# A change to a kernel

A Trainium2 kernel in Tile. Each change is traced through the code before it is run; then its result is given, and at the end why.

## The inputs

From the reference program:

~~~python
D_MODEL = 2048
BATCH = 1
SEQ = 256
DEPTH = 1
D_MIX = D_MODEL
ATTN_WIDTH = D_MIX // 2
SSM_WIDTH = D_MIX - ATTN_WIDTH
DIFF_HEAD_DIM = 64
N_DIFF_HEADS = ATTN_WIDTH // (2 * DIFF_HEAD_DIM)
SSM_GROUP = 16
N_SSM_GROUPS = SSM_WIDTH // SSM_GROUP
SSM_STATE = 64
D_FF = ((8 * D_MODEL) // 3 + 255) // 256 * 256
Q_BLOCK = 128
DT_MIN = 1e-3
DT_MAX = 1e-1
LN_EPS = 1e-5
RMS_EPS = 1e-5
DEEPNORM_ALPHA = (2 * DEPTH) ** 0.25
DEEPNORM_BETA = (8 * DEPTH) ** -0.25
FFN_RES_WEIGHT = 0.5
N_SUBLAYERS = 3
IN_COLS = 3 * ATTN_WIDTH + SSM_WIDTH
kernel_name = 'hymba_style_diffattn_s5_macaron_deepnorm_adaln'
~~~

The reference program's inputs, by name, type and shape:

~~~text
x: float32 [1, 256, 2048]
c: float32 [1, 2048]
w_cond: float32 [1, 2048, 18432]
b_cond: float32 [1, 18432]
ffn1_w1: float32 [1, 2048, 5632]
ffn1_w3: float32 [1, 2048, 5632]
ffn1_w2: float32 [1, 5632, 2048]
w_in: float32 [1, 2048, 4096]
lambda_q1: float32 [1, 64]
lambda_k1: float32 [1, 64]
lambda_q2: float32 [1, 64]
lambda_k2: float32 [1, 64]
subln_g: float32 [1, 128]
ssm_a_re: float32 [1, 64, 64]
ssm_a_im: float32 [1, 64, 64]
ssm_log_dt: float32 [1, 64]
ssm_b_re: float32 [1, 64, 64, 16]
ssm_b_im: float32 [1, 64, 64, 16]
ssm_c_re: float32 [1, 64, 16, 64]
ssm_c_im: float32 [1, 64, 16, 64]
ssm_d: float32 [1, 1024]
glu_w: float32 [1, 1024, 1024]
glu_b: float32 [1, 1024]
w_out: float32 [1, 2048, 2048]
ffn2_w1: float32 [1, 2048, 5632]
ffn2_w3: float32 [1, 2048, 5632]
ffn2_w2: float32 [1, 5632, 2048]
ln_g: float32 [1, 3, 2048]
ln_b: float32 [1, 3, 2048]
~~~

## The kernel

This version passes the check below. Parts that the changes do not touch are left out, as marked.

~~~python
import math
from contextlib import ExitStack
import numpy as np
import concourse.bass as bass
import concourse.tile as tile
from concourse import mybir
from concourse.masks import make_identity
F32 = mybir.dt.float32
F32R = mybir.dt.float32r
I32 = mybir.dt.int32
AF = mybir.ActivationFunctionType
ALU = mybir.AluOpType
AX = mybir.AxisListType
D = 2048
T = 256
F = 5632
NK = D // 128
NF = F // 128
ALPHA = 2.0 ** 0.25
EPS = 1e-5
LAMBDA_INIT = 0.8 - 0.6 * math.exp(0.0)
PIECES = ((0, 16), (16, 16), (32, 12))
NH = 8
# ... lines 24 to 37 stand in the diff
GVM = (0.57, 0.65, 0.85, 0.4)
# ... lines 39 to 48 stand in the diff
S5_AT = 17
S5_STEP = 4
X_AT = (239, 240, 244, 250)
# ... lines 52 to 58 stand in the diff
    def __init__(self, engine):
        self.engine, self.ops = engine, []
    def __getattr__(self, name):
        def call(out, *a, **k):
            n = 1
            for d in out.shape[1:]:
                n *= d
            self.ops.append((0.07 + n / 960.0, lambda: getattr(self.engine, name)(out, *a, **k)))
        return call
    def take(self):
        ops, self.ops = self.ops, []
        return ops
class Meter:
# ... lines 72 to 90 left out
class Job:
    def __init__(self, mm, src, post=None, hold=False):
        self.mm, self.src, self.hold = mm, src, hold
        self.pre, self.post, self.bg = [], [post] if post else [], []
def tile_layer(tc, A, out):
    nc = tc.nc
    V, S, PE, SP, GP = Meter(nc.vector), nc.scalar, Meter(nc.tensor), nc.sync, nc.gpsimd
    with ExitStack() as ctx:
        sb = ctx.enter_context(tc.tile_pool(name="sb", bufs=1))
        ring = ctx.enter_context(tc.tile_pool(name="ring", bufs=2))
        gvp = ctx.enter_context(tc.tile_pool(name="gvp", bufs=2))
        tmp = ctx.enter_context(tc.tile_pool(name="tmp", bufs=2))
        dram = ctx.enter_context(tc.tile_pool(name="dram", bufs=1, space=bass.MemoryType.DRAM))
        psp = ctx.enter_context(tc.tile_pool(name="psp", bufs=8, space=bass.MemoryType.PSUM))
        ctx.enter_context(tc.manual_schedule())
        def psum():
            return psp.tile([128, 512], F32, tag="ps", name="ps")
        def slab(name, dt=F32):
            return sb.tile([128, D], dt, tag="slab", name=name, bufs=NSLAB)
        def small(shape, name, bufs=2, dt=F32, tag=None):
            return tmp.tile(shape, dt, tag=tag or name, name=name, bufs=bufs)
        def w1(shape, name):
            return small(shape, name, 5, tag="w1")
        def w2(shape, name):
            return small(shape, name, 3, tag="w2")
        def cells(t):
            n = [0]
            def take(name=None, w=NG, dt=F32):
                n[0] += 1
                v = t[:, (n[0] - 1) * NG:(n[0] - 1) * NG + w]
                return v.bitcast(dt) if dt != F32 else v
            return take
        ident = sb.tile([128, 128], F32, tag="ident", name="ident")
        make_identity(nc, ident)
        mask = sb.tile([128, 384], F32, tag="mask", name="mask")
        GP.memset(mask, 0.0)
# ... lines 127 to 150 stand in the diff
        scrB = dram.tile([8, 128, D], F32, tag="scrB", name="scrB")
# ... lines 152 to 158 stand in the diff
        GS = {b: small([128, NK], f"gs{b}", 1) for b in (0, 3, 6)}
        BT = {b: small([128, NK], f"bt{b}", 1) for b in (0, 3, 6)}
        def gv_load(k):
            while gv_n["load"] < min(k, len(gv_order), gv_n["cap"]):
                n = gv_n["load"]
                (kind, blk, i), j = gv_order[n]
                if kind == "p":
                    col, half = (blk + j % 2) * NK + 4 * i + j // 4, j // 2 % 2
                else:
                    col, half = blk * NK + 8 * i + j // 2, j % 2
                if n < EARLY:
                    if n % 2 == 0:
                        st["early"] = slab("early")
# ... lines 172 to 194 stand in the diff
            ks = slice(4 * i + j0, 4 * i + j1)
# ... lines 196 to 204 stand in the diff
                V.tensor_tensor(lb, lnbT[:, sub, ks], gs, op=ALU.mult)
                V.tensor_tensor(gs, gs, lngT[:, sub, ks], op=ALU.mult)
                V.tensor_tensor(bt, bt, lb, op=ALU.add)
            if j1 == 4:
                st["ready", blk, i] = True
            if ("xT", blk, i) in st:
                modulate(blk, i, j0, j1)
        def gv_end(u, acc):
            kind, blk, i = u
            if kind == "p":
                gv_later(DP, lambda: finish(u, acc, 0, 4))
                return
            sub, P = blk // 3, {}
            def total():
                v = acc.rearrange("p (j h) -> p j h", h=2)
                P["g"] = g = small([128, 8], "gcol")
                V.tensor_tensor(g, v[:, :, 0], v[:, :, 1], op=ALU.add)
                V.scalar_tensor_tensor(out=g, in0=g, scalar=1.0, in1=bcT[:, blk, 8 * i:8 * i + 8],
                                       op0=ALU.add, op1=ALU.add)
            def turned():
                P["p"] = psum()[0:8, 0:128]
                PE.transpose(P["p"], P["g"], ident)
            def store():
                g = w1([8, 128], "grow")
                V.tensor_scalar(g, P.pop("p"), 1.0 if sub == 1 else 0.5, None, op0=ALU.mult)
                GP.dma_start(growD[sub:sub + 1, i * 1024:(i + 1) * 1024].rearrange("o (a b) -> (o a) b", b=128), g)
                if i:
                    st["ready", blk] = True
            gv_later(DL, total)
            gv_later(DL + 4, turned)
            gv_later(DL + 5, store)
        def modulate(blk, q, j0=0, j1=4):
            x = st["xT", blk, q]
# ... lines 238 to 244 stand in the diff
                hi, lo, f = kx(st["U"][0], k), kx(st["U"][1], k), w1([128, T], "uf")
                S.activation(f, x[:, (k % 4) * T:(k % 4 + 1) * T], AF.Identity, scale=GS[blk][:, k:k + 1],
                             bias=BT[blk][:, k:k + 1])
                S.copy(hi, f)
                late.append((lo, f, hi))
        late = []
        def pay_late():
            while late:
                lo, f, hi = late.pop(0)
                V.tensor_tensor(lo, f, hi.bitcast(F32), op=ALU.subtract)
        pending = []
        def gv_later(n, f):
            pending.append(f)
# ... lines 258 to 261 left out
            stream.later(n, go)
        def gv_until(*key):
            while key not in st:
                if pending:
                    pending.pop(0)()
                else:
                    gv_step()
            pay_late()
        def drain():
            if st["lim"] is None:
                return
            st["gv_credit"] = min(st["gv_credit"], 1.0) + st["gv_max"]
            while V.t < PE.t + st["lim"]:
                gv = gv_n["done"] < len(gv_order) and st["gv_credit"] >= 1.0
                s5 = bg5 and PE.t >= st["s5_at"]
                if gv and not (s5 and gv_n["done"] >= st["gv_due"](stream.done)):
                    st["gv_credit"] -= 1.0
                    gv_step()
                elif s5:
                    cost, f = bg5.pop(0)
                    if f is None:
                        st["s5_at"] = PE.t + cost * S5_WAIT
# ... lines 284 to 287 left out
        def drain_s5():
            while bg5:
                f = bg5.pop(0)[1]
# ... lines 291 to 294 left out
        def open_phase(name):
            phase.close()
            st["ph"] = phase.enter_context(tc.tile_pool(name=name, bufs=2))
        def pslab(name, dt=F32):
            return st["ph"].tile([128, D], dt, tag="pslab", name=name)
        def vexp(V, o, x, take, n=NG):
# ... lines 301 to 303 left out
            V.tensor_scalar(k, k, MAGIC, None, op0=ALU.subtract)
# ... lines 305 to 345 left out
        def cmul(V, ore, oim, ar, ai, br, bi, t1, t2, conj_im=False):
# ... lines 347 to 355 left out
        def s5_prep():
            E = Later(V)
# ... lines 358 to 361 left out
            W = {}
# ... lines 363 to 393 left out
            first = E.take()
# ... lines 395 to 417 left out
            def quarter_ops(q):
                g0 = 8 * q
                def go():
                    B = [v3(W["f"][1][:, 1280:1792], i) for i in range(4)]
# ... lines 422 to 440 left out
            def pads(b, e):
                def go():
# ... lines 443 to 446 left out
                    for r in range(2):
                        src = W["a"][ps_, r * 512:(r + 1) * 512].rearrange("p (j g h) -> p g j h", j=4, h=16)
                        S.copy(X[ps_, r, :, :, e, :], src[:, gs])
                        src = W["a"][ps_, 1024 + r * 512:1024 + (r + 1) * 512].rearrange("p (j g h) -> p g j h",
# ... lines 451 to 454 left out
            def mats(b):
                def go():
# ... lines 457 to 472 left out
                    ks = small([128, 128], "ks", 2)
# ... lines 474 to 477 left out
            def tables(hf):
                g0 = 16 * hf
                def go():
# ... lines 481 to 502 left out
                    def store():
                        d = scrB[4 * hf:4 * hf + 4, :, 1280:2048].rearrange("b p (r x) -> p b r x", r=3)
                        for r in range(3):
                            src = W["cs"][:, r * 1024:(r + 1) * 1024] if r < 2 else W["rt"][:, 0:1024]
# ... lines 507 to 522 left out
        def lam_prep():
# ... lines 524 to 534 left out
        class Stream:
# ... lines 536 to 540 left out
            def later(self, n, f):
                self.due.setdefault(self.done + n, []).append(f)
            def add(self, jobs):
                self.q += jobs
            def load_to(self, k):
                while self.ld < min(k, len(self.q), self.limit):
                    t = ring.tile([128, CH], F32, tag="raw", name="raw", bufs=RAW)
                    src = self.q[self.ld].src
                    SP.dma_start(t if len(src.shape) == 2 else t.rearrange("p (a b) -> p a b", a=src.shape[1]), src)
                    self.raws[self.ld] = t
                    self.ld += 1
            def split_to(self, k, whole=True):
                while self.sp < min(k, len(self.q), self.limit):
                    self.load_to(self.sp + 1)
                    raw = self.raws.pop(self.sp)
                    if len(self.q) - 6 <= self.sp < len(self.q) - 4:
                        x = pslab("hilo", F32R)
                        hi, lo = x[:, 0:CH], x[:, CH:2 * CH]
                    else:
                        hi = ring.tile([128, CH], F32R, tag="hi", name="hi", bufs=AHEAD)
                        lo = ring.tile([128, CH], F32R, tag="lo", name="lo", bufs=AHEAD)
                    S.copy(hi, raw)
                    self.owed.append((lo, raw, hi))
                    self.parts[self.sp] = (hi, lo)
                    self.sp += 1
                    if whole:
                        self.pay()
            def pay(self):
                while self.owed:
                    lo, raw, hi = self.owed.pop(0)
# ... lines 571 to 595 left out
        stream = Stream()
        def pairs(name):
            return [slab(name + "h", F32R) for _ in range(2)], [slab(name + "l", F32R) for _ in range(2)]
        def kx(tiles, k, t0=0, t1=T):
            return tiles[k // 8][:, (k % 8) * T + t0:(k % 8) * T + t1]
        def put(hi, lo, src, scale, bias, on_act=0):
# ... lines 602 to 619 left out
        def form_b1(p, hi, lo, AH, AL, k0, t, first, last, c0=0, c1=512):
# ... lines 621 to 636 left out
        def last_block(B, ops, db, sub):
            held = []
# ... lines 639 to 677 left out
        def ln_token(sub, t):
# ... lines 679 to 687 left out
            if sub == 2:
                gb, bb = st["gb"]
                w = 512 if t else 1024
                for c in range(0, D, w):
# ... lines 692 to 696 left out
                    SP.dma_start(out[t * 128:(t + 1) * 128, cs], Y[:, cs])
                return
            if t == 0:
                nm = small([128, 1], "nm")
                V.scalar_tensor_tensor(out=nm, in0=mv[:, 0:1], scalar=-1.0, in1=rs, op0=ALU.mult, op1=ALU.mult)
            def normalise(q):
                cs = slice(q * 512, (q + 1) * 512)
                if t == 0:
                    S.activation(Y[:, cs], Y[:, cs], AF.Identity, scale=rs, bias=nm)
                else:
                    V.tensor_scalar(Y[:, cs], Y[:, cs], mv[:, 0:1], rs, op0=ALU.subtract, op1=ALU.mult)
# ... lines 708 to 712 left out
        def load_affine(sub, new, h):
# ... lines 714 to 716 left out
            for x, n in zip(st["gb"], ("lng", "lnb")):
                SP.dma_start(x[:, cs], A[n][sub:sub + 1, cs].to_broadcast([128, 1024]))
        def turn(ks, then):
            ps = {}
            for k2 in ks:
                for t in range(2):
                    st.pop(("norm", k2 // 2, t), lambda: None)()
            for t in range(2):
                for k2 in ks:
                    if t == 0:
                        ps[k2] = psum()
                    for i in range(2):
                        PE.transpose(ps[k2][:, i * 256 + t * 128:i * 256 + (t + 1) * 128],
                                     st["Y"][t][:, (2 * k2 + i) * 128:(2 * k2 + i + 1) * 128], ident)
                    if t == 1:
                        then(k2, ps[k2])
        def turn_mod(blk):
            def then(k2, p):
                gv_until("ready", blk, k2 // 2)
                for i in range(2):
                    k = 2 * k2 + i
                    put(kx(st["U"][0], k), kx(st["U"][1], k), p[:, i * T:(i + 1) * T],
                        GS[blk][:, k:k + 1], BT[blk][:, k:k + 1], i)
            return then
        def affine(t, q, last):
            def go():
# ... lines 743 to 745 left out
                V.tensor_tensor(Y, Y, gb[:, cs], op=ALU.mult)
                def add():
                    V.tensor_tensor(Y, Y, bb[:, cs], op=ALU.add)
                    if last:
                        st.pop("gb")
                stream.later(1, add)
            return go
        def new_stats():
            st["st"] = [small([128, 8, 6], f"st{t}", 1) for t in range(2)]
        def ffn(w13, wd, blk, passes, tiles, kept):
            jobs = []
            B = {}
# ... lines 758 to 804 stand in the diff
                        for t in range(2):
                            PE.transpose(p[:, j * T + t * 128:j * T + t * 128 + 128],
                                         s[t][:, (2 * i + j) * 128:(2 * i + j + 1) * 128], ident)
# ... lines 808 to 815 stand in the diff
                        B["ps", m] = [psum(), psum()]
                    form_b(B["ps", m], hi, lo, *st["U"], 2 * kp, kp == 0, kp == 7)
                def post():
                    if m == 0:
                        B["s"] = gated(B.pop(("ps", 0)))
                    else:
                        up_post(B.pop("s"), B.pop(("ps", 1)), slot)
                return Job(mm, halves(w13[b, m, kp // 2], kp % 2), post if kp == 7 else None)
            def mk_down(pi, db, c, nch, f):
                def mm(hi, lo):
                    if c == 0:
                        B["pd"] = [psum(), (psum(), psum()) if pi == 2 and db == 3 else psum()]
                    form_b(B["pd"], hi, lo, *st["H"], c * 2, c == 0, c == nch - 1)
                def post():
                    cs = slice(db * 512, (db + 1) * 512)
                    if pi == 0 and db == 0:
                        st["Y"] = [slab("Y"), slab("Y")]
                    for t in range(2):
                        p, y = B["pd"][t], st["Y"][t][:, cs]
                        if pi == 0:
                            S.copy(y, p)
                        elif pi == 1:
# ... lines 838 to 840 left out
                src = halves(wd[db, f // 4], f // 2 % 2)
                if pi == 2 and db == 3:
                    B["n"] = nch
                    if c >= nch - (6 if blk else 4):
                        return tail(c * 2, c == 0, c == nch - 1, src, c >= nch - 4)
                return Job(mm, src, post if c == nch - 1 else None)
            def load_z(db):
                def go():
                    cs = slice(db * 512, (db + 1) * 512)
                    if db == 0:
                        gv_until("ready", blk + 2)
                        st["G"] = slab("G")
                        if blk == 0:
                            st["X"] = [slab("X"), slab("X")]
                    if blk == 0:
                        for t in range(2):
                            SP.dma_start(st["X"][t][:, cs], A["x"][t * 128:(t + 1) * 128, cs])
                    GP.dma_start(st["G"][:, cs], growD[blk // 3:blk // 3 + 1, cs].to_broadcast([128, 512]))
                return go
            def z(db):
                def go():
                    cs = slice(db * 512, (db + 1) * 512)
                    def add():
                        for t in range(2):
                            y = st["Y"][t][:, cs]
                            V.scalar_tensor_tensor(out=y, in0=st["X"][t][:, cs], scalar=ALPHA, in1=y,
                                                   op0=ALU.mult, op1=ALU.add)
                        if db == 3:
                            st.pop("X")
                    for t in range(2):
                        y = st["Y"][t][:, cs]
                        V.tensor_tensor(y, y, st["G"][:, cs], op=ALU.mult)
                    stream.later(1, add)
                return go
# ... lines 875 to 889 stand in the diff
                for s in range(max(0, min(tiles - f0, nf)), nf, 4):
                    jobs += [mk_up((f0 + s) // 4, m, kp, s) for m in range(2) for kp in range(8)]
# ... lines 892 to 897 stand in the diff
                for db in range(4):
                    for c in range(nf // 2):
                        jobs.append(mk_down(pi, db, c, nf // 2, f0 + 2 * c))
            for db in range(4):
                jobs[X_AT[db]].post.append(load_z(db))
                jobs[Z_AT[db]].post.append(z(db))
            return jobs
        def mixer():
            jobs = []
            M = {}
            def chain(*fs):
                def go(i=0):
                    if fs[i]:
                        fs[i]()
                    if i + 1 < len(fs):
                        stream.later(1, lambda: go(i + 1))
                return go
            def mk_s(t, hf):
                def mm(hi, lo):
                    if hf == 0 and t % 2 == 0:
                        M["ps", t // 2] = psum()
                    M["pt"] = p = M["ps", t // 2][:, (t % 2) * T:(t % 2 + 1) * T]
                    for k in range(8):
                        between(8 * hf + k)
                        w = hi[:, k * 128:(k + 1) * 128]
                        PE.matmul(p, w, kx(st["U"][0], 8 * hf + k), start=hf == 0 and k == 0 and t % 2 == 0,
                                  stop=False, skip_group_check=True)
                        PE.matmul(p, w, kx(st["U"][1], 8 * hf + k), start=False, stop=False, skip_group_check=True)
                    for k in range(8):
                        PE.matmul(p, lo[:, k * 128:(k + 1) * 128], kx(st["U"][0], 8 * hf + k), start=False,
                                  stop=hf == 1 and k == 7, skip_group_check=True)
                def post():
                    s = w1([128, 4, 64], "sT")
                    S.copy(s, M["pt"].rearrange("p (c i) -> p i c", i=4))
                    if t % 2:
                        M.pop(("ps", t // 2))
                    S.dma_start(sD[t * 128:(t + 1) * 128], s)
                    if t % 4 == 3:
                        h = t // 4
                        if h == 0:
                            M["U4"] = slab("U4")
# ... lines 939 to 943 left out
                return Job(mm, halves(A["win_a"][t], hf), post if hf else None)
            def mk_qk(h, which, hf):
                def mm(hi, lo):
                    if hf == 0:
                        M["ps"] = psum()
                    form_a(M["ps"][:, 0:256], hi, lo, *st["U"], 8 * hf, hf == 0, hf == 1)
                def post():
                    if h == 0:
                        M[which] = slab(which)
                    S.copy(M[which][:, h * T:(h + 1) * T], M["ps"][:, 0:256])
                return Job(mm, halves(A["win_a"][8 + 2 * h + (which == "k")], hf), post if hf else None)
            def mk_v(db, c):
                def mm(hi, lo):
                    if c == 0:
                        M["pd"] = [psum(), psum()]
                    form_b(M["pd"], hi, lo, *st["U"], c * 2, c == 0, c == 7)
                def post():
# ... lines 961 to 996 left out
                    V.tensor_tensor(c, pv, X["bs"], op=ALU.mult)
# ... lines 998 to 1007 left out
                    V.tensor_tensor(d, c, X["bs"], op=ALU.mult)
# ... lines 1009 to 1061 left out
            def head(h):
# ... lines 1063 to 1084 left out
                def exps():
                    pr, nb = X["pr"], X["nb"]
                    X["sm"] = sm = small([128, 2, 2], "sm")
                    for c in range(2):
                        for t, cs in enumerate(parts):
                            S.activation(pr[:, c, cs], pr[:, c, cs], AF.Exp, scale=0.125, bias=nb[:, c, t:t + 1],
                                         accum_out=sm[:, c, t:t + 1])
# ... lines 1092 to 1111 left out
                def av():
# ... lines 1113 to 1120 left out
                    for t in range(2):
                        jk = w1([128, 128], "jk")
                        S.activation(jk, p[:, t * 128:(t + 1) * 128], AF.Square,
                                     accum_out=M["ssq"][:, 2 * h + t:2 * h + t + 1])
# ... lines 1125 to 1164 left out
            def mk_glu(j):
# ... lines 1166 to 1168 left out
                def post():
                    s, h = w1([128, T], "sg"), w1([128, T], "h")
                    if j == 0:
                        M["AH"], M["AL"] = pairs("A")
                    hh, hl = kx(M["AH"], 8 + j), kx(M["AL"], 8 + j)
                    S.activation(s, M["ps"][:, 0:256], AF.Sigmoid, bias=glub[:, j:j + 1])
                    stream.later(1, lambda: V.tensor_tensor(h, s, M["g"][:, j * T:(j + 1) * T], op=ALU.mult))
                    stream.later(2, lambda: S.copy(hh, h))
                    stream.later(3, lambda: V.tensor_tensor(hl, h, hh.bitcast(F32), op=ALU.subtract))
                return Job(mm, halves(A["gluw"][j // 2], j % 2), post)
            order = (0, 1, 4, 5, 6, 7, 2, 3)
            M["n"] = 8
            tail = last_block(M, lambda: (M["AH"], M["AL"]), 3, 1)
            def mk_o(db, i):
                c = order[i]
                def mm(hi, lo):
                    if i == 0:
                        M["pd"] = [psum(), (psum(), psum()) if db == 3 else psum()]
                    form_b(M["pd"], hi, lo, M["AH"], M["AL"], c * 2, i == 0, i == 7)
                def post():
                    for t in range(2):
                        residual(t, db, M["pd"][t])
                src = halves(A["wout"][db, c // 2], c % 2)
                if db == 3 and i >= 4:
                    return tail(c * 2, False, i == 7, src)
                return Job(mm, src, post if i == 7 else None)
            def load_gate():
                gv_until("ready", 5)
                st["G"] = slab("G")
                GP.dma_start(st["G"], growD[1:2, :].to_broadcast([128, D]))
                st["Y"] = st.pop("X")
                for t in range(2):
                    S.mul(st["Y"][t], st["Y"][t], ALPHA)
            def start_U():
                st.pop("U")
            g08 = small([128, 1], "g08", 1)
            V.tensor_scalar(g08, sublng, 1.0 - LAMBDA_INIT, None, op0=ALU.mult)
            jobs += [mk_s(t, hf) for hf in range(2) for t in range(8)]
            for h in range(NH):
                jobs += [mk_qk(h, w, hf) for w in "qk" for hf in range(2)]
            jobs += [mk_v(db, c) for db in range(2) for c in range(8)]
            jobs += [mk_glu(j) for j in range(8)]
            jobs += [mk_o(db, c) for db in range(4) for c in range(8)]
            for b in range(8):
                if b < 2:
                    jobs[8 + b].pre.append(s5_load(b))
                jobs[S5_AT + S5_STEP * b].pre.append(s5_batch(b))
            e = S5_AT + S5_STEP * 7 + 6
            jobs[e].post.append(load_y)
            jobs[e + 2].post.append(chain(*(gelu(range(2 * i, 2 * i + 2)) for i in range(4)), g_hi(0), g_lo(0), g_hi(1), g_lo(1)))
            for h in range(NH):
                weigh, av = head(h)
                jobs[H_AT + 4 * h].pre.append(weigh)
                jobs[AV_AT[h // 4] + h % 4].pre.append(av)
            jobs[64].post.append(start_U)
            jobs[O_AT[0]].post.append(chain(*o_scale(0, 4), o_norm(0, 4, 0), None, o_turn(0, 2), o_turn(2, 4)))
            jobs[O_AT[1]].post.append(chain(*o_scale(4, 8), o_norm(4, 6, 4), o_norm(6, 8, 4), o_turn(4, 6), None, o_turn(6, 8)))
            jobs[76].post.append(load_gate)
            return jobs
        open_phase("ph0")
        fill, rest = s5_prep()
        parts = [ffn(A["f1w13"], A["f1w2"], 0, [(4 * q, 4 * q + 4) for q in range(4)], NT1, KEEP[0]), mixer(),
                 ffn(A["f2w13"], A["f2w2"], 6, [(0, 8), (8, 16)], NT2, KEEP[1])]
        for p in parts:
# ... lines 1233 to 1241 stand in the diff
                    load_xT((gv_n["done"] - XA) // NK + 1)
                gv_step()
        def affines(sub, new, j):
            for h in range(2):
# ... lines 1246 to 1260 stand in the diff
            pay_late()
# ... lines 1262 to 1270 stand in the diff
        bg5.extend(fill)
        bg5.extend(rest)
        new_stats()
        n0 = stream.done
        st["gv_due"] = lambda n: 64 + 96.0 * (n - n0) / (GV_END - n0)
        st["lim"], st["gv_max"] = LIM[0], GVM[0]
        stream.run(len(parts[0]) - 4 * NT1 - QUIET)
        drain_s5()
        st["lim"] = None
        stream.run(QUIET)
        stream.flush()
        open_phase("ph1")
# ... lines 1283 to 1287 left out
        for i in range(4):
            stream.later(1 + i, lambda i=i: turn((4 + i,), turn_mod(3)))
        affines(0, slab, AFF[0])
        new_stats()
        st["lim"], st["gv_max"] = LIM[1], GVM[1]
        stream.run(len(parts[1]) - QUIET)
        st["lim"] = None
# ... lines 1295 to 1299 left out
        xT = slab("xT")
        def kept(k2, p):
            q = k2 // 2
            S.copy(xT[:, (k2 % 4) * 512:(k2 % 4 + 1) * 512], p)
            if k2 % 2:
                st["xT", 6, q] = xT[:, (q % 2) * 1024:(q % 2 + 1) * 1024]
# ... lines 1306 to 1308 left out
        stream.later(0, lambda: turn((2,), turn_mod(6)))
        stream.later(1, lambda: turn((3,), turn_mod(6)))
        for i in range(4):
            stream.later(2 + i, lambda i=i: turn((4 + i,), kept))
        affines(1, pslab, AFF[1])
        new_stats()
        st["lim"], st["gv_max"] = LIM[2], GVM[2]
        stream.run(2 * NT2)
        st["lim"], st["gv_max"] = LIM[3], GVM[3]
        stream.run(len(parts[2]) - 2 * NT2 - 24)
        st.pop("U")
        for h in range(2):
            stream.later(2 + 4 * h, lambda h=h: load_affine(2, slab, h))
        stream.run(24)
        stream.flush()
def layout(inp):
    a = {k: np.asarray(v) for k, v in inp.items()}
    o = {}
    x = a["x"][0]
    o["x"] = x
    def blocks(w):
# ... lines 1330 to 1337 stand in the diff
    o["lnbT"] = a["ln_b"][0].reshape(3, NK, 128).transpose(2, 0, 1)
    for i in (1, 2):
        o[f"f{i}w13"] = np.stack([blocks(a[f"ffn{i}_w{j}"][0]) for j in (1, 3)], 1)
        o[f"f{i}w2"] = (a[f"ffn{i}_w2"][0].reshape(NF // 4, 4, 128, 4, 512).transpose(3, 0, 2, 1, 4)
                        .reshape(4, NF // 4, 128, D))
    def cols(w):
        return w.reshape(-1, 128, w.shape[1] // 128, 128).transpose(2, 1, 0, 3)
    w = a["w_in"][0]
    q, k, s = (cols(w[:, i:i + 1024]) for i in (0, 1024, 3072))
    o["win_a"] = np.concatenate([s, np.stack([q, k], 1).reshape(16, 128, NK, 128)]).reshape(24, 128, D)
    o["win_v"] = blocks(w[:, 2048:3072])
    o["gluw"] = cols(a["glu_w"][0]).reshape(4, 2, 128, 1024).transpose(0, 2, 1, 3).reshape(4, 128, D)
    o["wout"] = blocks(a["w_out"][0])
    o["glub"] = a["glu_b"][0].reshape(8, 128).T
    o["sublng"] = a["subln_g"][0].reshape(128, 1)
    o["lamv"] = np.stack([a[f"lambda_{n}"][0] for n in ("q1", "k1", "q2", "k2")])
    def states(v):
        return v.reshape((32, 2, 64) + v.shape[2:]).swapaxes(0, 1).swapaxes(1, 2).reshape((128, 32) + v.shape[2:])
    o["s5a"] = np.stack([states(a["ssm_a_re"][0]), states(a["ssm_a_im"][0]),
                         states(np.repeat(a["ssm_log_dt"][0][:, None], 64, 1))], 1)
    o["s5bc"] = np.stack([states(v) for v in (a["ssm_b_re"][0], a["ssm_b_im"][0],
# ... lines 1359 to 1365 stand in the diff
    import concourse.bacc as bacc
    from concourse.bass_utils import run_bass_kernel_spmd
    arrays = layout(inputs)
    nc = bacc.Bacc("TRN2", target_bir_lowering=False, num_devices=1)
    aps = {k: nc.dram_tensor(f"in_{k}_dram", v.shape, mybir.dt.from_np(v.dtype), kind="ExternalInput").ap()
           for k, v in arrays.items()}
    out = nc.dram_tensor("out_0_dram", (T, D), F32, kind="ExternalOutput").ap()
    with tile.TileContext(nc) as tc:
        tile_layer(tc, aps, out)
    r = run_bass_kernel_spmd(nc, [{f"in_{k}_dram": v for k, v in arrays.items()}], core_ids=[0])
    return r.results[0]["out_0_dram"].reshape(1, T, D)
~~~

## The check

Each version is built for the chip and then run in the instruction-level simulator with its race detector on. The run must end, and the outputs must be finite and agree with the reference within bounds. A version can fail by a data race, a semaphore race, a deadlock, NaN or inf, wrong values, a read of memory that it has not written, or a refusal by the build. The simulator fills memory that was never written with NaN and refuses most reads of bytes that still belong to an earlier tile. Tile gives a tile its slot at its first write; tiles of one tag take their slots in the order in which the code first writes them, while other ready work may be reordered; a deadlock over slots is found when the kernel is built.

## Change 1, to the kernel above

~~~diff
--- before.py
+++ after.py
@@ -24,14 +24,14 @@
 NG = 32
 NSLAB = 12
 GVB = 4
-EARLY = 8
 CH = 1024
 DL = 2
 DP = 0
 RAW = 4
 AHEAD = 4
-KEEP = ((16, 17, 18, 19), (16, 17, 18, 19))
-NT1 = 20
+KEEP = ((20, 21, 22, 23), (16, 17, 18, 19))
+NT1 = 24
+EARLY = 12
 NT2 = 20
 XA = 16
 LIM = (2.6, 100.0, 100.0, 100.0)
@@ -39,10 +39,10 @@
 LAG = 8.0
 S5_WAIT = 2.0
 GV_END = 256
-GA = (0.9, 0.8)
+GA = (22, 24)
 UNITS = ([("p", 0, q) for q in range(4)] + [("g", 2, h) for h in range(2)] + [("p", 3, q) for q in range(4)]
          + [("g", 5, h) for h in range(2)] + [("p", 6, q) for q in range(4)] + [("g", 8, h) for h in range(2)])
-AFF = (1, 66)
+AFF = (1, 70)
 O_AT = (61, 69)
 H_AT = 21
 AV_AT = (57, 65)
@@ -52,7 +52,7 @@
 Z_AT = (242, 246, 251, 256)
 NOW = (4, 4)
 QUIET = 3
-RW = (4, 3, 52)
+RW = (8, 3, 64)
 MAGIC = 12582912.0
 NEG = -1.0e30
 class Later:
@@ -127,24 +127,34 @@
         for c0 in (0, 256):
             GP.affine_select(out=mask[:, c0:c0 + 128], in_=mask[:, c0:c0 + 128], compare_op=ALU.is_ge, fill=NEG,
                              base=0, pattern=[[-1, 128]], channel_multiplier=1)
-        shapes = dict(bcT=(9, NK), lngT=(3, NK), lnbT=(3, NK), s5a=(3, NG), s5d=(8,), glub=(8,), sublng=(1,))
+        shapes = dict(cT=(NK,), bcT=(9, NK), lngT=(3, NK), lnbT=(3, NK), s5a=(3, NG), s5d=(8,), glub=(8,), sublng=(1,))
         sizes = {k: int(np.prod(v)) for k, v in shapes.items()}
         cst = sb.tile([128, sum(sizes.values())], F32, tag="cst", name="cst")
-        sc = sb.tile([128, D], F32, tag="sc", name="sc")
-        for h in range(2):
-            SP.dma_start(sc[:, h * 1024:(h + 1) * 1024], A["c"][:, h * 1024:(h + 1) * 1024].to_broadcast([128, 1024]))
         SP.dma_start(cst, A["cst"])
         view, o = {}, 0
         for k, v in shapes.items():
             x = cst[:, o:o + sizes[k]]
             view[k] = x.rearrange("p (a b) -> p a b", a=v[0]) if len(v) == 2 else x
             o += sizes[k]
-        bcT, lngT, lnbT, s5a, s5d, glub, sublng = (view[k] for k in shapes)
+        cT, bcT, lngT, lnbT, s5a, s5d, glub, sublng = (view[k] for k in shapes)
         one = w1([128, 1], "one")
         V.memset(one, 1.0)
         S.activation(one, one, AF.Silu)
-        for h in range(2):
-            S.activation(sc[:, h * 1024:(h + 1) * 1024], sc[:, h * 1024:(h + 1) * 1024], AF.Silu)
+        identr = small([128, 128], "identr", 5, F32R, tag="w1")
+        V.tensor_copy(identr, ident)
+        scT, scH, scL = (small([128, NK], n, 1, d) for n, d in (("scT", F32), ("scH", F32R), ("scL", F32R)))
+        S.activation(scT, cT, AF.Silu)
+        V.tensor_copy(scH, scT)
+        V.tensor_tensor(scL, scT, scH.bitcast(F32), op=ALU.subtract)
+        sc = sb.tile([128, D], F32, tag="sc", name="sc")
+        for q in range(4):
+            p = psum()
+            for i in range(4):
+                for x in (scH, scL):
+                    k = 4 * q + i
+                    PE.matmul(p[:, i * 128:(i + 1) * 128], x[:, k:k + 1].to_broadcast([128, 128]), identr,
+                              start=x is scH, stop=x is scL, skip_group_check=True)
+            (V.tensor_copy if q % 2 == 0 else S.copy)(sc[:, q * 512:(q + 1) * 512], p)
         lam = sb.tile([128, 1], F32, tag="lam", name="lam")
         growD = dram.tile([3, D], F32, tag="growD", name="growD")
         scrA = dram.tile([8, 128, 1024], F32, tag="scrA", name="scrA")
@@ -152,7 +162,7 @@
         KD = dram.tile([8, 128, 128], F32, tag="KD", name="KD")
         sD = dram.tile([1024, 4, 64], F32, tag="sD", name="sD")
         yD = dram.tile([1024, 4, 64], F32, tag="yD", name="yD")
-        st = {"raw": RAW, "split": 2, "lim": None, "gv_max": 0.0, "gv_credit": 0.0, "s5_at": 0.0}
+        st = {"raw": RAW, "split": 2, "gvb": GVB, "lim": None, "gv_max": 0.0, "gv_credit": 0.0, "s5_at": 0.0}
         gv_order = [(u, kt) for u in UNITS for kt in range(NK)]
         gv_tiles, gv_n = {}, {"load": 0, "done": 0, "cap": NK}
         bg5 = []
@@ -172,23 +182,31 @@
                     t = st["early"][:, n % 2 * 1024:n % 2 * 1024 + 1024]
                 else:
                     t = gvp.tile([128, 1024], F32, tag="gv", name="gv", bufs=GVB)
-                SP.dma_start(t, A["w_cond"][col, :, half * 1024:(half + 1) * 1024])
+                src = A["w_cond"][col] if n >= 8 or n % 2 else A["wc0"][n // 4]
+                SP.dma_start(t, src[:, half * 1024:(half + 1) * 1024])
                 gv_tiles[n] = t, half
                 gv_n["load"] += 1
         def gv_step():
             n = gv_n["done"]
-            gv_load(n + GVB)
+            gv_load(n + st["gvb"])
             gv_n["done"] += 1
             t, half = gv_tiles.pop(n)
             u, j = gv_order[n]
             if j == 0:
                 st["acc"] = small([128, NK], "acc")
-            V.scalar_tensor_tensor(out=t, in0=t, scalar=1.0, in1=sc[:, half * 1024:(half + 1) * 1024],
-                                   op0=ALU.mult, op1=ALU.mult, accum_out=st["acc"][:, j:j + 1])
-            pay_late()
-            if n < NK and j % 4 == 3:
+            if n < 8 and n % 2 == 0:
+                if half == 0:
+                    st["shift"] = psum()[:, 0:1]
+                for k in range(8):
+                    PE.matmul(st["shift"], t[:, k * 128:(k + 1) * 128], scT[:, 8 * half + k:8 * half + k + 1],
+                              start=half == 0 and k == 0, stop=half == 1 and k == 7)
+            else:
+                V.scalar_tensor_tensor(out=t, in0=t, scalar=1.0, in1=sc[:, half * 1024:(half + 1) * 1024],
+                                       op0=ALU.mult, op1=ALU.mult, accum_out=st["acc"][:, j:j + 1])
+                pay_late()
+            if n < 4 * NK and j % 4 == 3:
                 finish(u, st["acc"], j // 4, j // 4 + 1)
-            elif n >= NK and j == NK - 1:
+            elif n >= 4 * NK and j == NK - 1:
                 gv_end(u, st.pop("acc"))
         def finish(u, acc, j0, j1):
             _, blk, i = u
@@ -196,9 +214,12 @@
             v = acc[:, 4 * j0:4 * j1].rearrange("p (j h b) -> p j b h", b=2, h=2)
             gs, bt = GS[blk][:, ks], BT[blk][:, ks]
             V.scalar_tensor_tensor(out=gs, in0=v[:, :, 1, 0], scalar=1.0, in1=v[:, :, 1, 1], op0=ALU.add, op1=ALU.add)
-            V.tensor_tensor(bt, v[:, :, 0, 0], v[:, :, 0, 1], op=ALU.add)
             V.tensor_tensor(gs, gs, bcT[:, blk + 1, ks], op=ALU.add)
-            V.tensor_tensor(bt, bt, bcT[:, blk, ks], op=ALU.add)
+            if (blk, i) == (0, 0) and j1 <= 2:
+                V.tensor_tensor(bt, st.pop("shift"), bcT[:, blk, ks], op=ALU.add)
+            else:
+                V.tensor_tensor(bt, v[:, :, 0, 0], v[:, :, 0, 1], op=ALU.add)
+                V.tensor_tensor(bt, bt, bcT[:, blk, ks], op=ALU.add)
             if blk:
                 sub = blk // 3 - 1
                 lb = small([128, 4], "lb")[:, 0:j1 - j0]
@@ -238,7 +259,7 @@
             if j1 == 4:
                 st.pop(("xT", blk, q))
             for k in range(4 * q + j0, 4 * q + j1):
-                if (blk, q) != (0, 0):
+                if blk:
                     put(kx(st["U"][0], k), kx(st["U"][1], k), x[:, (k % 4) * T:(k % 4 + 1) * T],
                         GS[blk][:, k:k + 1], BT[blk][:, k:k + 1], k % 2)
                     continue
@@ -758,47 +779,64 @@
             def mk_ko(i, b, m, kp):
                 k0, k1 = passes[i]
                 keep = 4 * b in kept
-                first = i == 0 or not keep
-                last = i == len(passes) - 1 or not keep
+                n = len(passes) - 1
+                first = i == 0 or not (keep or b == order(i)[0])
+                last = i == n or not (keep or b == order(i)[-1])
                 def mm(hi, lo):
                     if first and 2 * kp == k0:
                         B["ko", b, m] = [psum(), psum()]
                     form_b(B["ko", b, m], hi, lo, *st["U"], 2 * kp, first and 2 * kp == k0, last and 2 * kp + 2 == k1)
                 def post():
-                    if keep:
-                        if m == 0 and i == len(passes) - 1 and b < 4:
-                            B["s", b] = gated(B.pop(("ko", b, 0)))
-                        elif m == 1 and i == len(passes) - 1 and b < 4:
-                            up_post(B.pop(("s", b)), B.pop(("ko", b, 1)), 4 * b)
+                    if keep or not last:
                         return
                     ps = B.pop(("ko", b, m))
-                    n = [x for x in range(tiles // 4) if 4 * x not in kept].index(b)
-                    if i == 0 and m == 0:
-                        B["sum", b] = pslab("kosum") if n < 2 else slab("kosum")
+                    if i == n and ("sum", b) not in B:
+                        if m == 0:
+                            B["s", b] = gated(ps)
+                        else:
+                            up_post(B.pop(("s", b)), ps, 4 * b)
+                        return
+                    if m == 0 and ("sum", b) not in B:
+                        B["sum", b] = (pslab if b in ((1, 2) if blk else (3, 4)) else slab)("kosum")
                     a = [B["sum", b][:, (2 * m + t) * 512:(2 * m + t + 1) * 512] for t in range(2)]
                     for t in range(2):
-                        if i == 0:
+                        if ("added", b, m) not in B:
                             S.copy(a[t], ps[t])
                         else:
                             V.tensor_tensor(a[t], ps[t], a[t], op=ALU.add)
-                    if i == len(passes) - 1:
-                        if m == 0:
-                            B["a", b] = a
-                            stream.later(1, lambda: gated(a, a))
-                        else:
-                            s = B.pop(("a", b))
-                            stream.later(1, lambda: up_post(s, a, 4 * b))
+                    B["added", b, m] = True
+                    if i < n:
+                        return
+                    if m == 0:
+                        B["a", b] = a
+                        stream.later(1, lambda: gated(a, a))
+                        return
+                    s = B.pop(("a", b))
+                    if b < 4:
+                        stream.later(1, lambda: up_post(s, a, 4 * b))
+                    else:
+                        stream.later(1, lambda: hold(b, s, a))
                 return Job(mm, halves(w13[b, m, kp // 2], kp % 2), post if 2 * kp + 2 == k1 else None)
+            def order(i):
+                bs = [b for b in range(tiles // 4) if 4 * b not in kept]
+                return bs if (len(passes) - 1 - i) % 2 == 0 else bs[::-1]
+            def hold(b, s, ps):
+                x = gvp.tile([128, 1024], F32, tag="gv", name="held", bufs=GVB)
+                B["held", b] = [x[:, 0:512], x[:, 512:1024]]
+                for t in range(2):
+                    V.tensor_tensor(B["held", b][t], s[t], ps[t], op=ALU.mult)
             def gated(ps, s=None):
                 s = s or [w2([128, 512], "sg") for _ in range(2)]
                 for t in range(2):
                     S.activation(s[t], ps[t], AF.Silu)
                 return s
             def up_post(s, ps, slot):
+                for t in range(2):
+                    V.tensor_tensor(s[t], s[t], ps[t], op=ALU.mult)
+                turn_up(s, slot)
+            def turn_up(s, slot, n=2):
                 if slot == 0:
                     st["H"] = pairs("H")
-                for t in range(2):
-                    V.tensor_tensor(s[t], s[t], ps[t], op=ALU.mult)
                 def turned(i):
                     p = psum()
                     for j in range(2):
@@ -808,8 +846,8 @@
                     hh, hl = (kx(x, slot + 2 * i, 0, 2 * T) for x in st["H"])
                     S.copy(hh, p)
                     V.tensor_tensor(hl, p, hh.bitcast(F32), op=ALU.subtract)
-                stream.later(2, lambda: turned(0))
-                stream.later(3, lambda: turned(1))
+                stream.later(n, lambda: turned(0))
+                stream.later(n + 1, lambda: turned(1))
             def mk_up(b, m, kp, slot):
                 def mm(hi, lo):
                     if kp == 0:
@@ -875,15 +913,12 @@
             tail = last_block(B, lambda: st["H"], 3, blk // 3)
             for i, (k0, k1) in enumerate(passes):
                 n = len(jobs)
-                groups = [(0, 1), (2,), (3,), (4,)] if (i, blk) == (0, 0) else [(b,) for b in range(tiles // 4)]
-                for bs in groups:
-                    kps = range(k0 // 2, k1 // 2)
-                    if i == 0 and bs[0] == 0:
-                        jobs += [mk_ko(i, b, m, kp) for kp in kps for b in bs for m in range(2)]
-                    else:
-                        b, = bs
-                        jobs += [mk_ko(i, b, m, kp) for m in range(2) for kp in kps]
-                if (i, blk) != (0, 0):
+                kps = range(k0 // 2, k1 // 2)
+                bs = order(i) + [x // 4 for x in kept[::4]]
+                c = (0 if i else 1 if blk else 2)
+                jobs += [mk_ko(i, b, m, kp) for kp in kps for b in bs[:c] for m in range(2)]
+                jobs += [mk_ko(i, b, m, kp) for b in bs[c:] for m in range(2) for kp in kps]
+                if i or blk:
                     jobs[n].pre.append(lambda k0=k0, k1=k1: [gv_until("ready", blk, q) for q in range(k0 // 4, k1 // 4)])
             for pi, (f0, nf) in enumerate(PIECES):
                 n = len(jobs)
@@ -892,6 +927,10 @@
                 if pi == 1:
                     for s in range(0, tiles - f0, 4):
                         b = 4 + s // 4
+                        if 4 * b not in kept:
+                            jobs[n].pre.append(lambda b=b, s=s: turn_up(B.pop(("held", b)), s, 0))
+                            jobs[n + 2].post.append(lambda: st.update(gvb=GVB))
+                            continue
                         jobs[n + s].post.append(lambda b=b: B.update({("s", b): gated(B.pop(("ko", b, 0)))}))
                         jobs[n + s + 1].post.append(
                             lambda b=b, s=s: up_post(B.pop(("s", b)), B.pop(("ko", b, 1)), s))
@@ -1233,9 +1272,9 @@
             stream.add(p)
         st["U"] = pairs("U")
         xT = [slab("xT"), slab("xT")]
-        def load_xT(q):
+        def load_xT(q, j0=0, j1=4):
             st["xT", 0, q] = x = xT[q // 2][:, (q % 2) * 1024:(q % 2 + 1) * 1024]
-            SP.dma_start(x.rearrange("p (k t) -> p k t", t=T), A["xT"][:, 4 * q:4 * q + 4, :])
+            SP.dma_start(x[:, j0 * T:j1 * T].rearrange("p (k t) -> p k t", t=T), A["xT"][:, 4 * q + j0:4 * q + j1, :])
         def steps(n):
             for _ in range(n):
                 if gv_n["done"] in (XA, XA + 16, XA + 32):
@@ -1246,15 +1285,25 @@
                 stream.later(j + 4 * h, lambda h=h: load_affine(sub, new, h))
                 for t in range(2):
                     stream.later(j + 4 * h + 3 + 2 * t, affine(t, h, h and t))
-        gv_load(3)
-        load_xT(0)
-        gv_load(EARLY)
+        st["raw"] = 0
+        gv_load(4)
+        load_xT(0, 0, 2)
+        stream.load_to(1)
+        gv_load(8)
         stream.load_to(2)
-        gv_load(EARLY + GVB)
-        for n in range(8):
+        load_xT(0, 2, 4)
+        stream.load_to(3)
+        gv_load(12)
+        stream.load_to(4)
+        gv_load(NK)
+        for n in range(4):
+            gv_step()
+        stream.split_to(1)
+        for n in range(4):
             gv_step()
         pay_late()
         stream.split_to(2)
+        st["raw"] = RAW
         gv_n["cap"] = len(gv_order)
         def second():
             steps(NK - gv_n["done"])
@@ -1262,9 +1311,11 @@
             st["split"] = AHEAD
         stream.q[4].pre.append(second)
         for i in range(4 * NT1):
-            n = 8 + 2 * i + 2 if i < 4 else min(64, NK + math.ceil(min(i - 3, 16) * GA[0] + max(0, i - 19) * GA[1]))
+            n = (8 + 2 * i + 2 if i < 4 else NK + math.ceil((i - 3) * NK / (GA[0] - 3)) if i < GA[0] else
+                 min(64, 2 * NK + math.ceil((i - GA[0]) * NK / GA[1])))
             stream.q[i].bg.append(lambda n=n: steps(n - gv_n["done"]))
-        stream.q[2].post.append(lam_prep)
+        stream.q[2 * NT1].pre.append(lambda: st.update(gvb=GVB - 1))
+        stream.q[4 * NT1 + 4].post.append(lam_prep)
         stream.q[RW[0]].pre.append(lambda: st.update(raw=RW[1]))
         stream.q[RW[2]].pre.append(lambda: st.update(raw=RAW))
         stream.run(4 * NT1)
@@ -1330,8 +1381,9 @@
         return (w.reshape(-1, 4, 128, w.shape[1] // 512, 512).transpose(3, 0, 2, 1, 4)
                 .reshape(w.shape[1] // 512, -1, 128, D))
     o["xT"] = x.T.reshape(NK, 128, T).transpose(1, 0, 2)
-    o["c"] = a["c"]
+    o["cT"] = a["c"][0].reshape(NK, 128).T
     o["w_cond"] = a["w_cond"][0].T.reshape(9 * NK, 128, D)
+    o["wc0"] = a["w_cond"][0][:, 0:256].reshape(NK, 128, 2, 128).transpose(2, 1, 0, 3).reshape(2, 128, D)
     o["bcT"] = a["b_cond"][0].reshape(9, NK, 128).transpose(2, 0, 1)
     o["lng"], o["lnb"] = a["ln_g"][0], a["ln_b"][0]
     o["lngT"] = a["ln_g"][0].reshape(3, NK, 128).transpose(2, 0, 1)
@@ -1359,7 +1411,7 @@
                                               a["ssm_c_re"][0].swapaxes(1, 2), a["ssm_c_im"][0].swapaxes(1, 2))],
                          1).reshape(128, 4, 512)
     o["s5d"] = a["ssm_d"][0].reshape(8, 128).T
-    o["cst"] = np.concatenate([o.pop(k).reshape(128, -1) for k in ("bcT", "lngT", "lnbT", "s5a", "s5d", "glub",
+    o["cst"] = np.concatenate([o.pop(k).reshape(128, -1) for k in ("cT", "bcT", "lngT", "lnbT", "s5a", "s5d", "glub",
                                                                    "sublng")], 1)
     return {k: np.ascontiguousarray(v) for k, v in o.items()}
 def kernel(**inputs):
~~~

### Trace

1. The hunks, in order.
 - Constants: KEEP[0] moves to tiles 20..23, NT1 to 24, EARLY to 12, and GA, AFF and RW are retimed.
 - Constants load: `cT` joins `cst`. `sc` is now built by F32R matmuls with `identr` (tag w1), `scH` and `scL`, through `psum()`.
 - `st["gvb"]` becomes a variable look-ahead for tag gv.
 - `gv_load` reads `wc0` for even n < 8. `gv_step` puts those on the PE into `st["shift"]`. `finish` runs per quarter for all n < 64, and `modulate` takes the ACT path for all of blk 0.
 - `mk_ko` gets snake order, sums kept under `("sum", b)`, and `hold` into a gv slot. `turn_up` is split from `up_post`.
 - The job lists for the passes and for PIECES index 1 change.
 - The start-up sequence, `load_xT`, the step schedule and the place of `lam_prep` change.
 - `layout` gains `cT` and `wc0` and drops `c`.

2. Is the broadcast `sc` right? `cT[p,k] = c[128k+p]`. The matmul gives out[m,n] = sum over p of x[p,k]·I[p,n] = x[n,k], for every m. Columns `i*128` of group q hold k = 4q+i, so sc[:, 128k+n] is silu(c[128k+n]). scH and scL add up to scT.

3. Four groups share one bank, each with `start=x is scH`. The Trainium skill's PSUM page says `first_mm` clears bits over the whole bank, not data. Group i is finished (scH, then scL) before group i+1 starts, and PE matmuls run in program order, so no partial sum is lost. `scH`, `scL` and `identr` are written as F32R by VectorE before use; VectorE and ScalarE evacuate the banks.

4. `wc0`: reshape (16,128,2,128), transpose (2,1,0,3) gives wc0[j][p, 128k+m] = W[128k+p, 128j+m]. For n=0 col is 0 and half 0; n=2 is col 0, half 1; n=4 and 6 are col 1. The loader's `n // 4` gives 0,0,1,1. The matmul uses `scT[:, 8*half+k]`, so the 16 products accumulate one column from start (half 0, k 0) to stop (half 1, k 7). Both F32 operands are in SBUF and the output is a [128,1] PSUM view.

5. Are the unwritten even columns of `acc` read? For n<8 columns 0,2,4,6 stay empty. `gs` reads `v[:, :, 1, *]`, the odd ones. `bt` takes `st.pop("shift")` when `(blk, i) == (0, 0) and j1 <= 2`: calls at n=3 (j1=1) and n=7 (j1=2). From n=8 every column is written by VectorE. This one closes on that condition.

6. Is xT there whenever a quarter finishes? `load_xT(0, 0, 2)` and `load_xT(0, 2, 4)` precede the first `gv_step`. Quarters 1, 2, 3 load at done = 16, 32, 48, before units 1, 2, 3 first finish at n = 19, 35, 51. The lo halves wait in `late`; the job pre `gv_until("ready", ...)` ends in `pay_late()`, and `second` has its own `pay_late()` before job 4 reads k=2,3.

7. Step schedule: at i=21 n = 16+ceil(18·16/19) = 32, before pass 1 at job 24. At i=46 n=48, before pass 2 at 48. At i=70 n=64, before pass 3 at 72.

8. Snake for blk 0: order(0)=[4,3,2,1,0], order(1)=[0..4], order(2) reversed, order(3) forward. Block 0 is not `last` in pass 0 and not `first` in pass 1, so its banks carry over; pass 1 copies into the sum. Pass 2 to 3 carries again and adds. Block 4: copy in pass 0, carry from 1 to 2 and add, add in pass 3. Block 2 copies once and adds three times. All sixteen k tiles are counted once.

9. PSUM live count: the first interleave (blocks 4 and 3, two m, two t) takes 8 banks with the shift banks already read by `finish` and the `sc` banks evacuated. At a pass end, carried 4 plus kept block 5's 4 makes 8, and the preceding sums are already issued. Pass 3 has kept 4, current 2 and one or two transposes. It fits.

10. Slabs, limit 12: at the start U 4, xT[0] 1, early 6 give 11. The early slabs are consumed by n=11, and n=16 is reached by job 4, before block 2's sum at job 8 or later. Pass 3 has U 4, sums for 0,1,2 and H 4, which is 11, because xT was last read at n=63. In blk 0 blocks 3 and 4 use the two pslabs.

11. gv slots: `held` takes one of 4 at about job 93. From job 48 `gvb` is 3, so a step holds at most n..n+2, 3 tiles plus held. `jobs[n + 2].post` restores 4 after `turn_up(..., s, 0)` has queued its transposes at delays 0 and 1. Whether `stream.later(0, ...)` from a `pre` fires in the same turn rests on omitted Stream lines; `gv_later(DP, ...)` with DP=0 shows a delay of 0 is in use, though not from that place.

12. w2 has 3 slots. Block 5's `gated` now sits at jobs[n+4], `up_post` at n+5, and its second transpose three turns later, near n+8. Block 6 m=0 calls `gated` at n+7 and wants two slots with one free. Is that a cycle? The second Silu write waits on VectorE and PE reads of the old `s`. Those transposes sit on the PE behind job n+8 at most. That job's hi and lo are split up to AHEAD=4 jobs early, so their ACT copies should come before the stalled Silu. The transpose needs one PSUM bank: apart from the banks of the S5 preparation, at most two ps pairs and two transpose banks are live, 6 of 8. PE therefore likely reaches the release without ACT: a stall, not a cycle, provided the omitted run loop splits ahead.

13. Piece 1: `tiles - f0` = 8, so s=0 takes `held` for block 4 and s=4 takes block 5; `mk_up` covers blocks 6 and 7. New H is made at piece 1's first pre, after all piece 0 downs were issued. The job total stays 176+88 = 264, so X_AT and Z_AT still fit.

14. blk 6: order(0)=[3,2,1,0]; block 0 carries and goes to `gated(ps)` directly, having no sum. pslab sums 1 and 2 finish by job 64, with transposes by about 68; AFF[1]=70 loads the affine pslabs after that. AFF[0], used in the mixer, is unchanged, and the last add near 80 precedes Y at 87. `lam_prep` moves to job 100, still before the mixer.

15. Weighing: arithmetic, written-before-read and slot counts close on printed lines. The riskiest new access is block 5's w2 reuse at n+7, closed by PE not depending on the stalled Silu; next is the delay-0 transpose from a pre. Neither is shown to fail. The forecast is a pass.

Verdict before the run: it passes the check (chance of passing: 74 in 100).

### Result

The version passed the check. It also gave the right result on a Trainium2 chip.

## Why change 1 passed

A near version deadlocked:

~~~text
DeadlockException: Deadlock detected!
Tile bb_12463 (needed by I-12465, InstDMACopy from kernel.py::739) is waiting for a slot of tag 'pslab' of pool 'ph2' (bufs=2); all of that tag's slots are held by gb_12462, kosum_11120.
If the tiles on a line above must be live at the same time, raise bufs= for their tag or give some of them another tag.
  line 1426, in kernel: with tile.TileContext(nc) as tc:
~~~

From that version to this one:

~~~diff
--- before.py
+++ after.py
@@ -43,5 +43,5 @@
 UNITS = ([("p", 0, q) for q in range(4)] + [("g", 2, h) for h in range(2)] + [("p", 3, q) for q in range(4)]
          + [("g", 5, h) for h in range(2)] + [("p", 6, q) for q in range(4)] + [("g", 8, h) for h in range(2)])
-AFF = (1, 66)
+AFF = (1, 70)
 O_AT = (61, 69)
 H_AT = 21
@@ -798,6 +798,5 @@
                         return
                     if m == 0 and ("sum", b) not in B:
-                        B["sums"] = B.get("sums", 0) + 1
-                        B["sum", b] = pslab("kosum") if B["sums"] <= 2 else slab("kosum")
+                        B["sum", b] = (pslab if b in ((1, 2) if blk else (3, 4)) else slab)("kosum")
                     a = [B["sum", b][:, (2 * m + t) * 512:(2 * m + t + 1) * 512] for t in range(2)]
                     for t in range(2):
~~~

It holds because both `pslab` slots are free when the affine tiles ask for them. In `ffn` for blk 6 `order(0)` is [3,2,1,0] and `order(1)` is [0,1,2,3], so the block summed first finishes last. A pass has 40 jobs; in the second, block 2 ends at job 63 and block 3 at job 71. Their transposes follow three and four jobs later, at 66 and 67 for block 2 and at 74 and 75 for block 3.

The passing line `b in ((1, 2) if blk else (3, 4))` gives the pslabs to blocks 1 and 2, and `AFF = (1, 70)` asks for `gb` and `bb` after both have been read.

The near version counted `B["sums"] <= 2`, which picks blocks 3 and 2, and asked at 66. The message shows `gb_12462` in one slot and `kosum_11120` in the other, with `bb_12463` waiting; the kosum is likely block 3's. The load of `bb` is issued on `SP`, the queue that also carries the weight chunks through `load_to`. A chunk that the PE needs before block 3's transposes would then stand behind it, which likely closes the cycle; the lines that set how far ahead chunks are loaded are left out. In blk 0 both lines choose blocks 4 and 3.

The deciding rule, two slots both held, comes from the message. Each of the two edits alone was not run.

The trace in hindsight. Step 14 decided it: pslab sums 1 and 2 are read out by about 68, before `AFF[1]` = 70. It left out the shared `SP` queue, and step 15 ranked the w2 reuse higher.

Step 9 is false in "Pass 3 has kept 4, current 2 and one or two transposes": at job 72 block 0's four carried banks and block 5's four make 8, with no transpose yet. The two banks of m = 0 free after job 73, and block 0's transposes come near 78 and 79.

The pass settles the doubts of step 11 (delay 0 from a pre) and step 12 (w2 wait) for this schedule; both rested on left-out Stream lines. The chip run gave the right result.

To carry over. When a change reverses the order in which blocks finish, recheck which blocks hold slots that a later load on the same queue as their remaining inputs will ask for. Compare each holder's last read with the job at which that load is issued.
